# A change to a kernel

A Trainium2 kernel in raw Bass. Each change is traced through the code before it is run; then its result is given, and at the end why.

## The inputs

From the reference program:

~~~python
D_MODEL = 2048
BATCH = 1
SEQ = 512
DEPTH = 1
DEC_BATCH = 8
DEC_SEQ = 4
PAST_LEN = 4096
PAGE_SIZE = 128
MIX_WIDTH = D_MODEL
GROUP_WIDTH = MIX_WIDTH // 4
HEAD_DIM = 128
N_HEADS_GRP = GROUP_WIDTH // HEAD_DIM
CHUNK_A = 128
POOL_WINDOWS = (2, 4, 8, 16)
POOL_STATE = max(POOL_WINDOWS) - 1
MLSTM_CHUNK = 64
CONV_W = 3
D_FF = ((8 * D_MODEL // 3) + 127) // 128 * 128
N_MEM = 256
MEM_HEADS = 4
MEM_HEAD_DIM = 128
MEM_WIDTH = MEM_HEADS * MEM_HEAD_DIM
N_IN = 10 * GROUP_WIDTH + 2 * N_HEADS_GRP
EPS = 1e-6
kernel_name = 'hybrid_headgroup_decoder_step'
~~~

The reference program's inputs, by name, type and shape:

~~~text
x_prompt: float32 [1, 512, 2048]
x_sample: float32 [8, 4, 2048]
mem_prompt: float32 [1, 256, 2048]
state_pool: float32 [1, 8, 15, 512]
state_conv: float32 [1, 8, 2, 512]
state_mlstm_c: float32 [1, 8, 4, 128, 128]
state_mlstm_n: float32 [1, 8, 4, 128]
state_mlstm_m: float32 [1, 8, 4]
state_ffn_conv: float32 [1, 8, 2, 11008]
cache_mem_k: float32 [1, 8, 256, 4, 128]
cache_mem_v: float32 [1, 8, 256, 4, 128]
norm_mix: float32 [1, 2048]
w_in: float32 [1, 2048, 5128]
w_s: float32 [1, 4, 128, 128]
b_s: float32 [1, 4, 128]
w_pool: float32 [1, 4, 128, 128]
pool_scale: float32 [1, 512]
b_gate: float32 [1, 8]
mlstm_norm: float32 [1, 512]
w_dconv: float32 [1, 3, 512]
w_out: float32 [1, 2048, 2048]
mem_norm: float32 [1, 2048]
w_kv: float32 [1, 2048, 1024]
norm_cross: float32 [1, 2048]
w_q: float32 [1, 2048, 512]
w_o: float32 [1, 512, 2048]
norm_ffn: float32 [1, 2048]
w_up: float32 [1, 2048, 11008]
w_fconv: float32 [1, 3, 11008]
w_down: float32 [1, 5504, 2048]
final_norm: float32 [2048]
~~~

## The kernel

This version passes the check below. Parts that the changes do not touch are left out, as marked.

~~~python
from contextlib import ExitStack
import numpy as np
import concourse.bass as bass
from concourse import mybir
F32 = mybir.dt.float32
F32R = mybir.dt.float32r
ALU = mybir.AluOpType
ACT = mybir.ActivationFunctionType
AX = mybir.AxisListType
P = 128
D = 2048
KD = D // P
SEQ = 512
NB, NT = 8, 4
NS = NB * NT
T = SEQ + NS
TH = T // 2
H = 4
# ... lines 19 to 22 left out
JF = DFF // P
CH = SEQ // P
# ... lines 25 to 51 left out
C_ID, C_ONE, C_TRI = 0, P, 2 * P
C_STRI = 3 * P
C_BLK = C_STRI + NS
C_PF = C_BLK + NB
# ... lines 56 to 58 left out
N_CST = C_EPS + 2
V_MEM, V_MIX, V_CROSS, V_FFN, V_FIN = [KD * n for n in range(5)]
# ... lines 61 to 91 left out
        self.eng, self.sem, self.at = eng, sem, Index(0)
    def __call__(self, ins):
        ins.then_inc(self.sem, 1)
        self.at = self.at + 1
        self.eng.wait_ge(self.sem, self.at.value())
    def enter(self, reg, per, first=0):
        self.start, self.per = self.at.const, per
        self.at = Index(self.at.const - first * per, reg, per)
# ... lines 100 to 102 left out
        self.at = Index(self.start + times * self.per)
class Place:
    def __init__(self, at, spans):
        self.at, self.spans = at, [list(s) for s in spans]
    def take(self, name, shape, dt=F32):
        n = -(-int(np.prod(shape[1:])) * 4 // 32) * 32
        for s in self.spans:
            if s[1] - s[0] >= n:
                s[0] += n
                return self.at(name, s[0] - n, shape, dt)
        raise ValueError(f"no room for {name}")
def build(nc, ins, outs):
    ctx = ExitStack()
    with ctx:
# ... lines 117 to 119 left out
        def at(name, offset, shape, dt=F32):
            return nc.alloc_sbuf_tensor_at(name, shape, dt, offset=base + offset)
        ACT_B, UNIT_B = KD * T * 4, UB * P * 4
        R_X = 0
        R_AH = R_X + ACT_B
# ... lines 125 to 129 left out
        R_CST = R_WL + RING * UNIT_B
# ... lines 131 to 134 left out
        R_FREE = R_MKV + 2 * H * NM * 4
        R_END = (nc.sbuf_usable_end - base) // 32 * 32
# ... lines 137 to 153 left out
        cst = at("cst", R_CST, [P, N_CST])
# ... lines 155 to 163 left out
        mix = Place(at, [(R_X, R_AH), (R_FREE, R_END)])
        qkv = mix.take("qkv", [P, 3, T])
        rows = mix.take("rows", [P, 3, T])
        q_in = mix.take("q_in", [P, T])
        k_tok = mix.take("k_tok", [P, CH + 1, P])
        v_tok = mix.take("v_tok", [P, CH + 1, P + 1])
        q_sum = Place(at, [(R_SQA, R_MKV)])
        q_one = q_sum.take("q_one", [P, NB * NS])
        inter_t = q_sum.take("inter_t", [P, P])
        stack = q_sum.take("stack", [P, NS])
        dmat = mix.take("dmat", [P, CH, P])
        dmat_s = mix.take("dmat_s", [NS, NS])
        state = mix.take("state", [P, CH, P + 1])
        c_smp = mix.take("c_smp", [P, NB, P])
        n_smp = mix.take("n_smp", [P, H, NB])
        cols = mix.take("cols", [P, 2, CH + 1, H])
        nq = mix.take("nq", [P, NS])
        h_tmp = mix.take("h_tmp", [P, NS])
        va_t = mix.take("va_t", [P, T])
        va_tok = mix.take("va_tok", [P, CH + 1, P])
        bs_t = mix.take("bs_t", [P, T])
        ws_t = mix.take("ws_t", [P, P])
        wd_t = mix.take("wd_t", [NS, NS])
        wp_t = mix.take("wp_t", [P, P])
        pe1 = mix.take("pe1", [P, PEXT])
# ... lines 189 to 195 stand in the diff
        scan_s = [gt.take(f"scan_s{n}", [H, NB, 2 + NT]) for n in range(2)]
        f_row = gt.take("f_row", [H, T])
        b_row = gt.take("b_row", [H, T])
        a_row = gt.take("a_row", [H, T])
        m_row = gt.take("m_row", [H, T])
        w_row = gt.take("w_row", [H, T])
        r3 = gt.take("r3", [H, 3, T])
        m_prev = gt.take("m_prev", [H, CH])
        ms_in = gt.take("ms_in", [H, NB])
        q_t = at("q_t", R_FREE, [P, H, T])
        assert R_FREE + H * T * 4 <= R_END
        vc_t = at("vc_t", R_AH, [P, NB, MT, GW])
        assert NB * MT * GW * 4 + 2 * NB * NS * 4 <= ACT_B and MT * GW == H * NM
        R_O = R_AL + FREE_LO * T * 4
        o_hi = at("o_hi", R_O, [P, H, T], F32R)
        o_lo = at("o_lo", R_O + H * T * 4, [P, H, T], F32R)
        cross = Place(at, [(R_AL, R_O)])
        prob = [cross.take(f"prob{n}", [P, H, NM]) for n in range(2)]
        prob_t = [cross.take(f"prob_t{n}", [P, H * MT, P]) for n in range(2)]
        top = [cross.take(f"top{n}", [P, H]) for n in range(2)]
        neg_top = [cross.take(f"neg_top{n}", [P, H]) for n in range(2)]
# ... lines 217 to 232 left out
        ps_a = ctx.enter_context(nc.psum_tensor("ps_a", [P, 2, 512], F32))
        ps_b = ctx.enter_context(nc.psum_tensor("ps_b", [P, 2, 512], F32))
        b4, b5, b6, b7 = ps_a[:, 0, :], ps_a[:, 1, :], ps_b[:, 0, :], ps_b[:, 1, :]
# ... lines 236 to 273 left out
        g_cols = sem("g_cols")
# ... lines 275 to 284 left out
        k_copied = sem("k_copied")
        prods = sem("prods")
# ... lines 287 to 290 left out
        sums = sem("sums")
# ... lines 292 to 330 left out
        s_padded = sem("s_padded")
        s_attended = sem("s_attended")
        s_copied = sem("s_copied")
        s_flipped = sem("s_flipped")
        s_hi_done = sem("s_hi_done")
        s_lo_done = sem("s_lo_done")
        fs_in = sem("fs_in")
        g_conv = sem("g_conv")
        g_silu = sem("g_silu")
        h_prod = sem("h_prod")
        h_hi_done = sem("h_hi_done")
        h_lo_done = sem("h_lo_done")
        gained = sem("gained")
        y_done = sem("y_done")
        y_out = sem("y_out")
        stored = sem("stored")
        dve_order = sem("dve_order")
        wall, x_d = ins["wall"], ins["x"]
        scratch = nc.dram_tensor("gate_rows", (H, 3, T), F32, kind="Internal").ap()
        K_MEM, K_MIX, K_Y, K_CROSS, K_FFN = [KD * n for n in range(5)]
        S_MIX, S_CROSS, S_FFN, S_FIN = range(4)
# ... lines 352 to 357 stand in the diff
            return ap.rearrange("p (a b) -> p a b", a=2)
        def out_view(o):
            q = o.mod(2)
            return ps_out[:, 2 * q:2 * q + 2, 0:TH]
        def out_bank(o, n):
            return ps_out[:, 2 * o.mod(2) + n, :]
        def memory_bank(o):
            return ps_a[:, o - 4, 0:NM] if o in (4, 5) else ps_out[:, o % 4, 0:NM]
        def split_place(n):
            if n.reg is None and n.const >= U_LDN + RING:
                return l_hi[:, n.const - U_LDN - RING, :], l_lo[:, n.const - U_LDN - RING, :]
            return w_hi[:, n.mod(RING), :], w_lo[:, n.mod(RING), :]
        def last_bank(i):
            return ps_out[:, (2 * (O_LDN % 2) + i) % 4, 0:TH]
        def half(ap, n):
            return ap[:, n * TH:(n + 1) * TH]
        def smp(ap, before):
            return ap[:, before + SEQ:before + SEQ + NB * (before + NT)].rearrange("p (b t) -> p b t", t=before + NT)
        def by_smp(ap):
            return ap.rearrange("p (b t) -> p b t", t=NT)
        def eps(n=P):
            return cst[0:n, C_EPS:C_EPS + 1]
        block = ctx.enter_context(nc.Block())
        @block.sync
        def _(sp):
# ... lines 383 to 393 left out
            sp.dma_start(cst[:, :], ins["cst"]).then_inc(cst_in, 16)
# ... lines 395 to 418 left out
        def _(pool):
# ... lines 420 to 423 left out
            def squares(group, n):
                if group:
                    pool.wait_ge(ssq, group)
                for k in range(KD):
# ... lines 428 to 431 left out
                    else:
                        pool.wait_ge(sq_added, c)
                        nc.gpsimd.tensor_tensor(sq_sum[:, 0:n], sq_sum[:, 0:n], sq_tmp[:, c % 2, 0:n],
                                                ALU.add).then_inc(sq_added, 1)
# ... lines 436 to 447 left out
            pool.wait_ge(g_cols, 2)
            pool.dma_start(n_smp[:, :, :], ins["n_smp"]).then_inc(smp_in, 16)
            def head_loads(h, i):
                pool.dma_start(rows[:, :, :], scratch[h].partition_broadcast(P)).then_inc(rows_in, 16)
                pool.dma_start(c_smp[:, :, :], ins["c_smp"][h]).then_inc(c_in, 16)
# ... lines 453 to 458 left out
                nc.gpsimd.tensor_tensor(ws_t[:, :], ws_t[:, :], cst[:, C_TRI:C_TRI + P],
                                        ALU.mult).then_inc(ws_ready, 1)
                nc.gpsimd.tensor_tensor(wd_t[:, :], wd_t[:, :], cst[0:NS, C_STRI:C_STRI + NS],
# ... lines 462 to 464 left out
            def head_stores(h, i, last=False):
# ... lines 466 to 473 left out
                pool.dma_start(outs["c_s"][h], c_smp[:, :, :]).then_inc(c_out, 16)
# ... lines 475 to 513 left out
            for n in range(2):
                for k in range(KD - n):
# ... lines 516 to 519 left out
                    else:
                        pool.wait_ge(sq_added, c)
                        nc.gpsimd.tensor_tensor(half(sq_sum, n), half(sq_sum, n), sq_tmp[:, c % 2, 0:TH],
                                                ALU.add).then_inc(sq_added, 1)
# ... lines 524 to 530 left out
        def _(act):
            def split_hi(n):
# ... lines 533 to 538 left out
                nc.scalar.activation(split_place(n)[0], w_raw[:, s, :], ACT.Copy).then_inc(hi_ready, 1)
# ... lines 540 to 547 left out
            def rms_root(group, dst, n=T):
                act.wait_ge(ssq, group + 1)
                nc.scalar.activation(halves(dst), ps_b[:, :, 0:n // 2], ACT.Sqrt, bias=eps(),
                                     scale=1.0 / D).then_inc(root, 1)
            def act_chunks(u, src, dst, gain=None, before={}):
                for k in range(KD):
# ... lines 554 to 557 left out
                    scale = 1.0 if gain is None else vec[:, gain + k:gain + k + 1]
                    nc.scalar.activation(dst[:, k, :], src[:, k, :], ACT.Copy, scale=scale).then_inc(act_hi, 1)
# ... lines 560 to 564 left out
            for k in range(KD):
# ... lines 566 to 569 left out
                nc.scalar.activation(m_hi[:, k, :], m_raw[:, k, :], ACT.Copy,
                                     scale=vec[:, V_MEM + k:V_MEM + k + 1]).then_inc(act_hi, 1)
# ... lines 572 to 576 left out
            for o in range(1, 8):
# ... lines 578 to 581 left out
                if o == 4:
                    act.wait_ge(cst_in, 16)
                    act.wait_ge(mem_ssq, 1)
                    nc.scalar.activation(rstd_m, ps_b[:, 0, 0:NM], ACT.Sqrt, bias=eps(),
                                         scale=1.0 / D).then_inc(mem_root, 1)
                for k in range(done, min(done + 3, KD) if o > 1 else 0):
                    if k % 4 == 0:
                        act.wait_ge(x_in[k // 4], 16)
                    nc.scalar.activation(a_hi[:, k, :], x_t[:, k, :], ACT.Copy,
                                         scale=vec[:, V_MIX + k:V_MIX + k + 1]).then_inc(act_hi, 1)
# ... lines 592 to 598 left out
            for m in range(MT):
                nc.scalar.activation(mv_t[:, m, :], ps_a[:, m, :], ACT.Copy).then_inc(mv_ready, 1)
# ... lines 601 to 604 left out
                    nc.scalar.activation(y, y, ACT.Sigmoid).then_inc(o_gate, 1)
                else:
                    y = y_t[:, y_at("A", j - H), :]
                    nc.scalar.activation(y, y, ACT.Gelu_apprx_tanh).then_inc(u_act, 1)
            splits(Index(U_PRE))
            rms_root(S_MIX, rstd[:, :])
            act.wait_ge(f_ready, 1)
            nc.scalar.activation(m_row[:, :], f_row[:, :], ACT.Exp).then_inc(f_exp, 1)
            act.wait_ge(f_exp1, 1)
            nc.scalar.activation(w_row[:, :], m_row[:, :], ACT.Ln).then_inc(f_log, 1)
            for j in range(1, 5):
                splits(Index(U_PRE + 2 * j))
                o_or_u(j - 1)
            act.wait_ge(g_rows, 1)
            nc.scalar.activation(r3[:, 1, :], r3[:, 1, :], ACT.Exp, scale=-1.0).then_inc(g_exps, 1)
            nc.scalar.activation(r3[:, 2, :], w_row[:, :], ACT.Exp, scale=-1.0).then_inc(g_exps, 1)
            nc.scalar.activation(b_row[:, :], b_row[:, :], ACT.Exp).then_inc(g_exps, 1)
            for j in range(5, 8):
                splits(Index(U_PRE + 2 * j))
                o_or_u(j - 1)
            act.wait_ge(g_tr, 1)
# ... lines 626 to 632 stand in the diff
                def slot(j):
                    splits(Index(U_MIX + 2 * (j + PAN * h)))
                slot(0)
                slot(1)
                slot(2)
                slot(3)
                act.wait_ge(clamped, (i + 1).value())
                nc.scalar.activation(dmat[:, :, :], dmat[:, :, :], ACT.Exp).then_inc(decayed, 1)
                nc.scalar.activation(dmat_s[:, :], dmat_s[:, :], ACT.Exp).then_inc(decayed, 1)
                slot(4)
                act.wait_ge(tok_tr, (i + 1).value())
# ... lines 644 to 651 stand in the diff
                nc.scalar.activation(va_t[:, :], va_t[:, :], ACT.Gelu_apprx_tanh).then_inc(v_act, 1)
                slot(5)
                slot(6)
                act.wait_ge(h_ready, (i + 1).value())
                nc.scalar.activation(q_in[:, :], h_t, ACT.Square).then_inc(h_sq, 1)
                slot(7)
                act.wait_ge(va_tr, (i + 1).value())
                nc.scalar.activation(va_tok[:, 0:CH, :].rearrange("p c d -> p (c d)"), b4, ACT.Copy).then_inc(va_copied, 1)
                nc.scalar.activation(va_tok[0:NS, CH, :], b5[0:NS, 0:P], ACT.Copy).then_inc(va_copied, 1)
                nc.scalar.activation(q_in[:, 0:SEQ], b7, ACT.Sqrt, bias=eps(), scale=1.0 / P).then_inc(h_root, 1)
                nc.scalar.activation(q_in[:, SEQ:T], b6[:, 0:NS], ACT.Sqrt, bias=eps(), scale=1.0 / P).then_inc(h_root, 1)
            act.wait_ge(b_done, H - 1)
            act_chunks(U_OUT, y_t, a_hi, before={
                y_at("C", H - 1): lambda: act.wait_ge(c_done, H),
                y_at("D", H - 1): lambda: act.wait_ge(d_done, H),
                y_at("A", H - 1): lambda: act.wait_ge(a_done, H),
                y_at("B", H - 1): lambda: act.wait_ge(b_done, H)})
            def square_x(first, group, m):
                act.wait_ge(evacuated, (m + (first + 1)).value())
                c = m + group * KD
                act.wait_ge(sq_added, (c - 1).value())
# ... lines 673 to 687 left out
            def exps(i):
# ... lines 689 to 691 left out
                for h in range(H):
                    nc.scalar.activation(prob[i % 2][:, h, :], ps_score[i % 2][:, h // 2, h % 2 * NM:(h % 2 + 1) * NM],
                                         ACT.Exp, bias=neg_top[i % 2][:, h:h + 1], scale=SCALE,
                                         accum_out=p_sum[i % 2][:, h:h + 1]).then_inc(exped, 1)
            def exps_s():
                act.wait_ge(s_topped, 1)
                nc.scalar.activation(prob_s[:, :], ps_sscore, ACT.Exp, bias=s_neg[:, :], scale=SCALE,
                                     accum_out=s_sum[:, :]).then_inc(s_exped, 1)
            def turn_left(i):
# ... lines 701 to 703 left out
                nc.scalar.activation(prob_t[i % 2][:, 0:4, :], b6.rearrange("p (n t) -> p n t", n=4),
                                     ACT.Copy).then_inc(turn_a, 1)
            def out_hi(i):
                act.wait_ge(attended, i + 1)
                nc.scalar.activation(o_hi[:, :, P * i:P * i + P], ps_value[i % 2], ACT.Copy).then_inc(o_hi_done, 1)
# ... lines 709 to 719 left out
            nc.scalar.activation(o_tok[:, :], ps_svalue, ACT.Copy).then_inc(s_copied, 1)
# ... lines 721 to 724 left out
            nc.scalar.activation(o_hi[:, :, SEQ:T], ps_sflip.rearrange("p (h t) -> p h t", h=H), ACT.Copy)\
                .then_inc(s_hi_done, 1)
            for m in range(KD):
# ... lines 728 to 730 left out
                nc.scalar.activation(a_hi[:, m, :], x_t[:, m, :], ACT.Copy,
                                     scale=vec[:, V_FFN + m:V_FFN + m + 1]).then_inc(act_hi, 1)
            split_hi(Index(U_FFN + 2))
            split_hi(Index(U_FFN + 3))
            def hidden(u0, j, c, first):
# ... lines 736 to 743 left out
                nc.scalar.activation(h_hi[:, j, 0:SEQ], cv[0][:, 0:SEQ], ACT.Copy).then_inc(h_hi_done, 1)
                nc.scalar.activation(by_smp(h_hi[:, j, SEQ:T]), smp(cv[0], 2)[:, :, 0:NT], ACT.Copy).then_inc(h_hi_done, 1)
# ... lines 746 to 755 left out
            def final_root(n):
                act.wait_ge(ssq, S_FIN + n + 1)
                nc.scalar.activation(half(rstd, n), ps_b[:, n, 0:TH], ACT.Sqrt, bias=eps(), scale=1.0 / D).then_inc(root, 1)
            def final_square(i):
# ... lines 760 to 765 left out
                if n:
                    act.wait_ge(sq_done, c + 1)
                    nc.scalar.activation(x, x, ACT.Copy, scale=vec[:, V_FIN + m:V_FIN + m + 1]).then_inc(gained, 1)
# ... lines 769 to 779 left out
        def _(pe):
            def ident(n=P):
                return cst[0:n, C_ID:C_ID + n]
            def ones(n=P, m=P):
                return cst[0:n, C_ONE:C_ONE + m]
# ... lines 785 to 817 left out
            def sum_squares(group, n=T):
                pe.wait_ge(sq_added, (group + 1) * KD)
                for k in range(2):
                    m = nc.tensor.matmul(ps_b[:, k, 0:n // 2], ones(), sq_sum[:, k * n // 2:(k + 1) * n // 2],
                                         start=True, stop=True)
                m.then_inc(ssq, 1)
            def keep_warm(n):
                for _ in range(n):
                    nc.tensor.matmul(b4[:, 0:P], ident(), ones(), start=True, stop=True)
# ... lines 827 to 845 left out
            def memory_squares(first):
                for k in range(first, first + KD // 2):
                    pe.wait_ge(mem_sq, k + 1)
                    m = nc.tensor.matmul(ps_b[:, 0, 0:NM], ones(), m_sq[:, k, :], start=k == 0, stop=k == KD - 1)
                if first:
                    m.then_inc(mem_ssq, 1)
            pe.wait_ge(warm_in, 1)
            for _ in range(WARM_FIRST):
                nc.tensor.matmul(b4[:, 0:P], sq_tmp[:, 0, 0:P], sq_tmp[:, 0, P:2 * P], start=True, stop=True)
            memory_output(0, chunk_waits(K_MEM))
            memory_output(1)
            pe.wait_ge(cst_in, 16)
            memory_output(2, between=lambda: memory_squares(0))
            memory_output(3, between=lambda: memory_squares(KD // 2))
            for o in range(4, 8):
                memory_output(o)
            output(Index(O_GATE), Index(U_GATE), a_hi, a_lo, wait_chunk=chunk_waits(K_MIX))
            pe.wait_ge(evacuated, O_MEM + 8)
            for h in range(H):
                for m in range(MT):
                    t = nc.tensor.transpose(ps_a[:, m, P * h:P * h + P], vt_mem[:, h, P * m:P * m + P], ident())
            t.then_inc(mv_tr, 1)
            def gates_by_token():
# ... lines 869 to 878 stand in the diff
                    output(i.times(PAN) + (O_MIX + j), i.times(2 * PAN) + (U_MIX + 2 * j), a_hi, a_lo)
                slot(0)
                slot(1)
                slot(2)
                slot(3)
                pe.wait_ge(evacuated, (i.times(PAN) + O_MIX + 3).value())
                for c in range(CH):
                    nc.tensor.transpose(b4[:, P * c:P * c + P], qkv[:, 1, P * c:P * c + P], ident())
# ... lines 887 to 894 stand in the diff
                pe.wait_ge(prods, (i + 1).value())
                pe.wait_ge(c_in, (i + 1).times(16).value())
                for b in range(NB):
                    j = b % 4
                    m = nc.tensor.matmul(b5[NS * j:NS * j + NS, P:2 * P], q_one[:, NS * b:NS * b + NS], c_smp[:, b, :],
                                         start=b < 4, stop=b >= 4)
                m.then_inc(inter, 1)
                pe.wait_ge(k_copied, (i + 1).times(CH + 1).value())
                for c in range(CH):
# ... lines 904 to 911 stand in the diff
                nc.tensor.matmul(b5[:, 0:NS], v_tok[0:NS, CH, 0:P], dmat_s[:, :], start=False, stop=True).then_inc(updates, 1)
                slot(5)
                pe.wait_ge(chained, (i.times(2) + 1).value())
                for c in range(CH):
                    m = nc.tensor.matmul(b4[:, P * c:P * c + P], v_tok[:, c, 0:P], dmat[:, c, :],
                                         start=True, stop=c == 0)
                    if c:
# ... lines 919 to 925 stand in the diff
                nc.tensor.matmul(b7, ones(), q_in[:, 0:SEQ], start=True, stop=True)
                nc.tensor.matmul(b6[:, 0:NS], ones(), q_in[:, SEQ:T], start=True, stop=True)
                pe.wait_ge(v_act, (i + 1).value())
                for c in range(CH):
                    nc.tensor.transpose(b4[:, P * c:P * c + P], va_t[:, P * c:P * c + P], ident())
                nc.tensor.transpose(b5[0:NS, 0:P], va_t[:, SEQ:T], ident()).then_inc(va_tr, 1)
                slot(7)
                pe.wait_ge(va_copied, (i + 1).times(2).value())
                pe.wait_ge(ws_ready, (i + 1).times(2).value())
                for c in range(CH):
                    nc.tensor.matmul(b4[:, P * c:P * c + P], va_tok[:, c, :], ws_t[:, :], start=True, stop=True)
                nc.tensor.matmul(b5[:, 0:NS], va_tok[0:NS, CH, :], wd_t[:, :], start=True, stop=True)
                pe.wait_ge(h_root, (i + 1).times(2).value())
                pe.wait_ge(pooled, (i + 1).value())
                pe.wait_ge(wp_in, (i + 1).times(16).value())
                nc.tensor.matmul(b6[:, 0:TH], wp_t[:, :], y_t[:, y_at("B", h), 0:TH], start=True, stop=True)
                nc.tensor.matmul(b7[:, 0:TH], wp_t[:, :], y_t[:, y_at("B", h), TH:T], start=True, stop=True).then_inc(mixed, 1)
            def token_squares():
                pe.wait_ge(mem_root, 1)
                sum_squares(S_MIX)
            for j in range(2 * H):
# ... lines 947 to 980 left out
            def turn_s():
                pe.wait_ge(s_normed, 1)
                for m in range(MT):
                    t = nc.tensor.transpose(ps_sturn[:, P * m:P * m + P], prob_s[:, P * m:P * m + P], ident())
# ... lines 985 to 993 left out
            def turn(i):
# ... lines 995 to 998 left out
                for h in range(H):
                    for m in range(MT):
                        n = h * MT + m
                        t = nc.tensor.transpose(ps_b[:, n // 4, n % 4 * P:n % 4 * P + P],
                                                prob[i % 2][:, h, P * m:P * m + P], ident())
# ... lines 1004 to 1036 left out
            nc.tensor.transpose(ps_sflip, o_tok[:, :], ident()).then_inc(s_flipped, 1)
# ... lines 1038 to 1110 left out
            def final_sum(n):
                pe.wait_ge(sq_added, (S_FIN + n + 1) * KD - n)
                m = nc.tensor.matmul(ps_b[:, n, 0:TH], ones(), half(sq_sum, n), start=True, stop=n == 0)
                if n:
                    c = (S_FIN + n + 1) * KD - 1
                    pe.wait_ge(sq_done, c + 1)
                    m = nc.tensor.matmul(ps_b[:, n, 0:TH], ones(), sq_tmp[:, c % 2, 0:TH], start=False, stop=True)
# ... lines 1118 to 1131 left out
        def _(dve):
            tt, ts, stt = nc.vector.tensor_tensor, nc.vector.tensor_scalar, nc.vector.scalar_tensor_tensor
            copy = nc.vector.tensor_copy
# ... lines 1135 to 1143 left out
            def chunk_lo(count, dst, src, hi, gain=None):
# ... lines 1145 to 1147 left out
                else:
                    stt(dst, src, vec[:, gain:gain + 1], hi, ALU.mult, ALU.subtract).then_inc(act_lo, 1)
# ... lines 1150 to 1165 left out
            def add_to_x(o, m):
                tt(halves(x_t[:, m, :]), out_view(o), halves(x_t[:, m, :]), ALU.add).then_inc(evacuated, 1)
            def conv3(dst, src, taps):
                n = CEXT - 2
                link(ts(dst[:, 0:n], src[:, 0:n], taps(0), None, ALU.mult))
                link(stt(dst[:, 0:n], src[:, 1:n + 1], taps(1), dst[:, 0:n], ALU.mult, ALU.add))
                return stt(dst[:, 0:n], src[:, 2:n + 2], taps(2), dst[:, 0:n], ALU.mult, ALU.add)
# ... lines 1173 to 1202 left out
            def token_square(k):
                c = S_MIX * KD + k
                dve.wait_ge(sq_done, c + 1)
                if k == 0:
                    copy(sq_sum[:, :], sq_tmp[:, c % 2, :]).then_inc(sq_added, 1)
                else:
                    dve.wait_ge(sq_added, c)
                    tt(sq_sum[:, :], sq_sum[:, :], sq_tmp[:, c % 2, :], ALU.add).then_inc(sq_added, 1)
# ... lines 1211 to 1219 left out
            def by_chunk(row):
                return row.rearrange("p (c t) -> p c t", t=P)
            SHIFTS_P, SHIFTS_S = [1 << n for n in range(7)], [1, 2]
            def gates_1():
# ... lines 1224 to 1229 left out
                link(ts(gate[:, :], gate[:, :], vec[:, V_BG:V_BG + 1], None, ALU.add))
                link(copy(b_row[:, :], gate[32:32 + H, :]))
                stt(f_row[:, :], b_row[:, :], -1.0, b_row[:, :], ALU.mult, ALU.min).then_inc(f_ready, 1)
                dve.wait_ge(f_exp, 1)
                ts(m_row[:, :], m_row[:, :], 1.0, None, ALU.add).then_inc(f_exp1, 1)
            def gates_2():
                dve.wait_ge(f_log, 1)
                lp, ls = scan_p[0][:, :, P // 2:], scan_s[0][:, :, 2:]
                stt(lp, by_chunk(b_row[:, 0:SEQ]), 0.0, by_chunk(w_row[:, 0:SEQ]), ALU.min, ALU.subtract)
                link(stt(ls, by_smp(b_row[:, SEQ:T]), 0.0, by_smp(w_row[:, SEQ:T]), ALU.min, ALU.subtract))
                bp = scan(scan_p, P // 2, SHIFTS_P, ALU.add)
                bs = scan(scan_s, 2, SHIFTS_S, ALU.add)
                copy(by_chunk(b_row[:, 0:SEQ]), bp)
                link(copy(by_smp(b_row[:, SEQ:T]), bs))
                link(tt(a_row[:, :], gate[0:H, :], b_row[:, :], ALU.subtract))
            def gates_3():
# ... lines 1246 to 1249 left out
                copy(scan_p[0][:, :, P // 2:], by_chunk(a_row[:, 0:SEQ]))
                link(copy(scan_s[0][:, :, 2:], by_smp(a_row[:, SEQ:T])))
# ... lines 1252 to 1254 left out
                for c in range(CH):
                    t1 = P * c + P
                    link(ts(m_row[:, P * c:t1], top_p[:, c, :], m_prev[:, c:c + 1], None, ALU.max))
                    if c < CH - 1:
                        link(tt(m_prev[:, c + 1:c + 2], b_row[:, t1 - 1:t1], m_row[:, t1 - 1:t1], ALU.add))
                dve.wait_ge(smp_in, 16)
                link(tt(by_smp(m_row[:, SEQ:T]), top_s, ms_in[:, :].unsqueeze(2).broadcast_to([H, NB, NT]), ALU.max))
            def gates_4():
                m_p, m_s = by_chunk(m_row[:, 0:SEQ]), by_smp(m_row[:, SEQ:T])
                ts(r3[:, 0, :], m_row[:, :], -1.0, None, ALU.mult)
                tt(by_chunk(r3[:, 1, 0:SEQ]), m_p, m_prev[:, :].unsqueeze(2).broadcast_to([H, CH, P]), ALU.subtract)
                tt(by_smp(r3[:, 1, SEQ:T]), m_s, ms_in[:, :].unsqueeze(2).broadcast_to([H, NB, NT]), ALU.subtract)
                link(tt(w_row[:, :], b_row[:, :], m_row[:, :], ALU.add))
                tt(by_chunk(b_row[:, 0:SEQ]), by_chunk(a_row[:, 0:SEQ]), m_p[:, :, P - 1:P].broadcast_to([H, CH, P]),
                   ALU.subtract)
                tt(by_smp(b_row[:, SEQ:T]), by_smp(a_row[:, SEQ:T]), m_s[:, :, NT - 1:NT].broadcast_to([H, NB, NT]),
# ... lines 1271 to 1285 left out
            dve.wait_ge(g_cols, 2)
# ... lines 1287 to 1290 left out
            def head(h, i, last=False):
# ... lines 1292 to 1295 left out
                def col(t, n):
                    return t[:, bass.ds(h + n, 1)]
                splits(u_(0))
                evac(o_(0), u_(0) + 1, qkv[:, 0, :])
                splits(u_(1))
                summed(u_(1) + 1)
                stt(halves(qkv[:, 1, :]), out_view(o_(1)), SCALE, halves(rstd[:, :]), ALU.mult, ALU.mult)\
                    .then_inc(evacuated, 1)
                splits(u_(2))
                evac(o_(2), u_(2) + 1, qkv[:, 2, :])
                dve.wait_ge(evacuated, (o_(2) + 1).value())
                dve.wait_ge(rows_in, (i + 1).times(16).value())
                link(tt(q_in[:, :], qkv[:, 0, :], rows[:, 1, :], ALU.mult))
                tt(by_smp(nq[:, :]), by_smp(q_in[:, SEQ:T]),
                   n_smp[:, h, :].unsqueeze(2).broadcast_to([P, NB, NT]), ALU.mult)
                far = (NB - 1) * (NS + NT)
                copy(q_one[:, 0:far].rearrange("p (b x) -> p b x", x=NS + NT)[:, :, 0:NT], by_smp(q_in[:, SEQ:T - NT]))
                copy(q_one[:, far:far + NT], q_in[:, T - NT:T])
                for c in range(CH):
                    ts(dmat[:, c, :], rows[:, 0, P * c:P * c + P], cols[:, 0, c, bass.ds(h, 1)], 0.0, ALU.add, ALU.min)
                ts(dmat_s[:, :], rows[0:NS, 0, SEQ:T], cols[0:NS, 0, CH, bass.ds(h, 1)], 0.0, ALU.add, ALU.min)\
                    .then_inc(clamped, 1)
                splits(u_(3))
                evac(o_(3), u_(3) + 1, va_t[:, :])
                splits(u_(4))
                dve.wait_ge(tok_tr, (i + 1).value())
                copy(v_tok[:, 0:CH, 0:P], b5.rearrange("p (c d) -> p c d", d=P))
                dve.wait_ge(decayed, (i + 1).times(2).value())
                link(tt(dmat[:, :, :].rearrange("p c t -> p (c t)"), b7, dmat[:, :, :].rearrange("p c t -> p (c t)"),
# ... lines 1325 to 1339 stand in the diff
                fac = [cst[:, bass.ds(h * 4 + (C_PF + k), 1)] for k in range(4)]
                y_b = y_t[:, y_at("B", h), :]
                t_p, t_s = qkv[:, 1, 0:PST + SEQ], rows[:, 0, 0:NB * (PST + NT)].rearrange("p (b t) -> p b t", b=NB)
                e_p, e_s = pe2[:, 0:PST + SEQ], smp(pe2, PST)
                link(stt(pe2[:, 1:PEXT], pe1[:, 0:PEXT - 1], fac[0], pe1[:, 1:PEXT], ALU.mult, ALU.add))
                stt(t_p[:, 3:], e_p[:, 1:PST + SEQ - 2], fac[1], e_p[:, 3:], ALU.mult, ALU.add)
                link(stt(t_s[:, :, 3:], e_s[:, :, 1:PST + NT - 2], fac[1], e_s[:, :, 3:], ALU.mult, ALU.add))
                stt(e_p[:, 7:], t_p[:, 3:PST + SEQ - 4], fac[2], t_p[:, 7:], ALU.mult, ALU.add)
                link(stt(e_s[:, :, 7:], t_s[:, :, 3:PST + NT - 4], fac[2], t_s[:, :, 7:], ALU.mult, ALU.add))
                stt(y_b[:, 0:SEQ], e_p[:, 7:PST + SEQ - 8], fac[3], e_p[:, PST:], ALU.mult, ALU.add)
                link(stt(by_smp(y_b[:, SEQ:T]), e_s[:, :, 7:PST + NT - 8], fac[3], e_s[:, :, PST:], ALU.mult, ALU.add))
                inv = cst[:, bass.ds(h * (PST + 1) + C_INV, PST)]
                link(tt(y_b[:, 0:PST], y_b[:, 0:PST], inv, ALU.mult))
                tt(y_b[:, 0:PST], y_b[:, 0:PST], pe1[:, PST:2 * PST], ALU.subtract)
                stt(y_b[:, PST:SEQ], y_b[:, PST:SEQ], col(cst, C_PW), pe1[:, 2 * PST:PST + SEQ], ALU.mult, ALU.subtract)
                stt(by_smp(y_b[:, SEQ:T]), by_smp(y_b[:, SEQ:T]), col(cst, C_PW), smp(pe1, PST)[:, :, PST:],
                    ALU.mult, ALU.subtract).then_inc(pooled, 1)
                splits(u_(5))
                dve.wait_ge(updates, (i + 1).value())
                link(copy(state[:, 0, :], update(0)))
                for c in range(1, CH):
                    dec = rows[:, 1, P * c + P - 1:P * c + P]
# ... lines 1362 to 1368 stand in the diff
                copy(den_t[:, 0:P], dmat[:, 0, :])
                for c in range(1, CH):
                    m = stt(den_t[:, P * c:P * c + P], q_in[:, P * c:P * c + P], state[:, c - 1, P:P + 1], dmat[:, c, :],
                            ALU.mult, ALU.add)
                m.then_inc(chained, 1)
                y_d = y_t[:, y_at("D", h), :]
                evac(o_(5), u_(5) + 1, y_d)
                splits(u_(6))
                dve.wait_ge(sums, (i + 1).value())
                stt(q_in[:, 0:SEQ], b7, -1.0, rows[:, 2, 0:SEQ], ALU.mult, ALU.max)
                link(stt(q_in[:, SEQ:T], b5[:, 64:64 + NS], -1.0, rows[:, 2, SEQ:T], ALU.mult, ALU.max))
                tt(q_in[:, 0:SEQ], b7, q_in[:, 0:SEQ], ALU.max)
                link(tt(q_in[:, SEQ:T], b5[:, 64:64 + NS], q_in[:, SEQ:T], ALU.max))
                link(nc.vector.reciprocal(q_in[:, :], q_in[:, :]))
                tt(h_t[:, 0:SEQ], b4, q_in[:, 0:SEQ], ALU.mult)
# ... lines 1384 to 1390 stand in the diff
                evac_ext(o_(6), u_(6) + 1, dx_e, 2)
                tt(dx_e[:, 2:2 + SEQ], dx_e[:, 2:2 + SEQ], y_d[:, 0:SEQ], ALU.mult)
                link(tt(smp(dx_e, 2)[:, :, 2:], smp(dx_e, 2)[:, :, 2:], by_smp(y_d[:, SEQ:T]), ALU.mult))
                link(conv3(dcv, dx_e, lambda k: vec[:, bass.ds(h * 3 + (V_DC + k), 1)]))
                splits(u_(7))
                y_c = y_t[:, y_at("C", h), :]
                dve.wait_ge(h_root, (i + 1).times(2).value())
                link(nc.vector.reciprocal(q_in[:, :], q_in[:, :]))
                link(tt(h_t, h_t, q_in[:, :], ALU.mult))
                stt(y_c, h_t, col(vec, V_MN), y_c, ALU.mult, ALU.mult).then_inc(c_done, 1)
                if last:
                    dve.wait_ge(b_done, H - 1)
                    for k in range(y_at("C", h) + 1):
                        if k == y_at("C", h):
                            dve.wait_ge(c_done, H)
                        mix_lo(k)
                evac(o_(7), u_(7) + 1, y_d)
                dve.wait_ge(evacuated, (o_(7) + 1).value())
                tt(y_d[:, 0:SEQ], y_d[:, 0:SEQ], dcv[:, 0:SEQ], ALU.mult)
                tt(by_smp(y_d[:, SEQ:T]), by_smp(y_d[:, SEQ:T]), smp(dcv, 2)[:, :, 0:NT], ALU.mult).then_inc(d_done, 1)
                dve.wait_ge(mixed, (i + 1).value())
                dve.wait_ge(a_in, (i + 1).times(48).value())
                y_a = y_t[:, y_at("A", h), :]
                tt(va_t[:, 0:SEQ], b4, bs_t[:, 0:SEQ], ALU.add)
                link(tt(h_tmp[:, :], b5[:, 0:NS], bs_t[:, SEQ:T], ALU.add))
                tt(y_a[:, 0:SEQ], va_t[:, 0:SEQ], y_a[:, 0:SEQ], ALU.mult)
                tt(y_a[:, SEQ:T], h_tmp[:, :], y_a[:, SEQ:T], ALU.mult).then_inc(a_done, 1)
                if last:
                    dve.wait_ge(d_done, H)
                    mix_lo(y_at("D", h))
                ts(halves(y_b), ps_b[:, :, 0:TH], col(vec, V_PS), None, ALU.mult).then_inc(b_done, 1)
# ... lines 1422 to 1427 stand in the diff
            dve.wait_ge(u_act, H)
            dve.wait_ge(o_gate, H)
            for h in range(H - 1):
                head(h, Index(h))
            head(H - 1, Index(H - 1), last=True)
            dve.wait_ge(b_done, H)
            mix_lo(y_at("B", H - 1))
            splits(Index(U_OUT))
            def out_proj(j, split=True):
                if split:
                    splits(j.times(2) + U_OUT)
                summed(j.times(2) + (U_OUT + 1))
                add_to_x(j + O_OUT, j.value())
            dve.wait_ge(x_back[0], 16)
            out_proj(Index(0), split=False)
            out_proj(Index(1))
            for n in range(1, 4):
                dve.wait_ge(x_back[n], 16)
            for m in range(2, KD - 2):
                out_proj(Index(m))
            out_proj(Index(KD - 2))
            splits(Index(U_OUT + 2 * (KD - 1)))
# ... lines 1450 to 1461 left out
            def tops(i):
                dve.wait_ge(scored, i + 1)
                link(nc.vector.tensor_reduce(top[i % 2][:, :], ps_score[i % 2].rearrange("p a (h m) -> p (a h) m", m=NM),
                                             AX.X, ALU.max))
                ts(neg_top[i % 2][:, :], top[i % 2][:, :], -SCALE, None, ALU.mult).then_inc(topped, 1)
            def over_sum(i):
                dve.wait_ge(exped, H * (i + 1))
                link(nc.vector.reciprocal(p_inv[i % 2][:, :], p_sum[i % 2][:, :]))
                tt(prob[i % 2][:, :, :], prob[i % 2][:, :, :], p_inv[i % 2][:, :].unsqueeze(2).broadcast_to([P, H, NM]),
# ... lines 1471 to 1474 left out
            for k in range(2):
                two = q_t[:, 2 * k:2 * k + 2, :]
                copy(q_pad[k][:, :, 0:far].rearrange("p h (b x) -> p h b x", x=NS + NT)[:, :, :, 0:NT],
                     two[:, :, SEQ:T - NT].rearrange("p h (b t) -> p h b t", t=NT))
                m = copy(q_pad[k][:, :, far:far + NT], two[:, :, T - NT:T])
            m.then_inc(pad_ready, 1)
            def turn_right(i):
# ... lines 1482 to 1484 left out
                copy(prob_t[i % 2][:, 4:8, :], b7.rearrange("p (n t) -> p n t", n=4)).then_inc(turn_v, 1)
# ... lines 1486 to 1493 left out
            link(nc.vector.tensor_reduce(s_top[:, :], ps_sscore, AX.X, ALU.max))
# ... lines 1495 to 1505 left out
            copy(p_pad[:, :, :].rearrange("p n (b x) -> p n b x", x=NS + NT)[:, :, :, 0:NT],
# ... lines 1507 to 1572 left out
            def final_norm(n, k):
                y = half(x_t[:, k, :], n)
                stt(y, y, vec[:, V_FIN + k:V_FIN + k + 1], half(rstd, n), ALU.mult, ALU.mult).then_inc(y_done, 1)
            normed_y = 0
            for i in range(2 * KD):
# ... lines 1578 to 1582 left out
                tt(x, last_bank(i), x, ALU.add).then_inc(evacuated, 1)
# ... lines 1584 to 1592 left out
            for k, end in Y_PARTS[1]:
                y = x_t[:, k:end, TH:T]
                tt(y, y, half(rstd, 1).unsqueeze(1).broadcast_to([P, end - k, TH]), ALU.mult).then_inc(y_done, end - k)
def weight_units(i):
    def cols(w, a):
# ... lines 1598 to 1603 left out
    at = 0
# ... lines 1605 to 1608 left out
    for n in range(8):
        put(panel(cols(i["w_kv"][0], P * n)))
# ... lines 1611 to 1614 left out
    for part in (6, 0):
        for h in range(H):
            put(panel(cols(w_in, part * GW + P * h)))
    for h in range(H):
        for part in (3, 4, 5, 1, 2, 8, 9, 7):
            put(panel(cols(w_in, part * GW + P * h)))
    w_out = i["w_out"][0].reshape(4, H, P, D)[["ABCD".index(x) for x in MIXERS]].swapaxes(0, 1).reshape(D, D)
    for m in range(KD):
        put(panel(cols(w_out, P * m)))
    for m in range(H):
        put(panel(cols(i["w_q"][0], P * m)))
    for m in range(0, KD, 2):
        put(panel(np.concatenate([cols(w_o, P * m), cols(w_o, P * m + P)])))
    for c0 in range(0, JF, GRP):
        n = min(GRP, JF - c0)
        for c in range(c0, c0 + n):
            put(panel(cols(w_up, P * c)))
            put(panel(cols(w_up, DFF + P * c)))
        rows = w_down[P * c0:P * (c0 + n)]
        if n == GRP:
            for m in range(KD):
                put(panel(cols(rows, P * m)))
        else:
            for m in range(0, KD, 2):
                two = np.concatenate([cols(rows, P * m), cols(rows, P * m + P)])
# ... lines 1640 to 1642 left out
def constants():
    c = np.zeros((P, N_CST), np.float32)
    c[:, C_ID:C_ID + P] = np.eye(P)
    c[:, C_ONE:C_ONE + P] = 1
    c[:, C_TRI:C_TRI + P] = np.triu(np.ones((P, P)))
    for b in range(NB):
        s = slice(NT * b, NT * b + NT)
        c[s, C_STRI + NT * b:C_STRI + NT * b + NT] = np.triu(np.ones((NT, NT)))
        c[s, C_BLK + b] = 1
# ... lines 1652 to 1665 left out
    for at, name in ((V_MEM, "mem_norm"), (V_MIX, "norm_mix"), (V_CROSS, "norm_cross"), (V_FFN, "norm_ffn")):
# ... lines 1667 to 1674 left out
def laid_out(i):
# ... lines 1676 to 1679 left out
    for b in range(NB):
        s = slice(NT * b, NT * b + NT)
# ... lines 1682 to 1685 left out
    pair = by_feature(up).reshape(P, 2, JF, NB, 2).transpose(0, 2, 1, 3, 4).reshape(P, 2 * JF, 2 * NB)
    taps = by_feature(i["w_fconv"][0]).reshape(P, 2, JF, 3).transpose(0, 2, 1, 3).reshape(P, 2 * JF, 3)
    heads = lambda a: a.reshape(NB, -1, H, P).transpose(2, 3, 0, 1)
    return {
# ... lines 1690 to 1692 left out
        "cst": constants(),
# ... lines 1694 to 1696 left out
        "c_smp": i["state_mlstm_c"][0].transpose(1, 3, 0, 2),
# ... lines 1698 to 1705 left out
        "ffn_st": pair,
# ... lines 1707 to 1743 left out
~~~

## The check

Each version is built for the chip and then run in the instruction-level simulator with its race detector on. The run must end, and the outputs must be finite and agree with the reference within bounds. A version can fail by a data race, a semaphore race, a deadlock, NaN or inf, wrong values, a read of memory that it has not written, or a refusal by the build. The simulator fills memory that was never written with NaN and refuses most reads of bytes that still belong to an earlier tile.

## Change 1, to the kernel above

~~~diff
--- before.py
+++ after.py
@@ -189,7 +189,10 @@
         pe2 = mix.take("pe2", [P, PEXT])
         dx_e, dcv = pe1[:, 0:CEXT], pe2[:, 0:CEXT]
         den_t, h_t = qkv[:, 1, 0:SEQ], qkv[:, 1, :]
-        vws = [qkv[:, 2, 0:4 * P], qkv[:, 0, 0:4 * P]]
+        vws = qkv[:, 2, 0:2 * P]
+        RT = P // NS
+        own_two = mix.take("own_two", [P, RT, 2])
+        own = mix.take("own", [P, 2])
         gt = Place(at, [(R_X + 3 * T * 4, R_AH)])
         gate = gt.take("gate", [P, T])
         scan_p = [gt.take(f"scan_p{n}", [H, CH, P // 2 + P]) for n in range(2)]
@@ -352,6 +355,8 @@
         def update(c):
             return b4[:, (P + 1) * c:(P + 1) * c + P + 1] if c < CH - 1 else b7[:, 0:P + 1]
         N_AT = P + 4
+        def pair(j):
+            return b6[:, 0:2 * P] if j % 2 == 0 else b5[:, 2 * P:4 * P]
         def y_at(mixer, h):
             return h * 4 + MIXERS.index(mixer)
         def halves(ap):
@@ -626,7 +631,7 @@
             act.wait_ge(rows_out, 32)
             by_tok = b4[:, 0:2 * (CH + 1) * H].rearrange("p (q c h) -> p q c h", q=2, h=H)
             nc.scalar.activation(cols[:, :, 0:CH, :], by_tok[:, :, 0:CH, :], ACT.Copy).then_inc(g_cols, 1)
-            nc.scalar.activation(cols[0:NS, :, CH, :], by_tok[0:NS, :, CH, :], ACT.Copy).then_inc(g_cols, 1)
+            nc.scalar.activation(cols[:, :, CH, :], by_tok[:, :, CH, :], ACT.Copy).then_inc(g_cols, 1)
             o_or_u(7)
             for h in range(H):
                 i = Index(h)
@@ -644,8 +649,8 @@
                 for c in range(CH):
                     nc.scalar.activation(k_tok[:, c, :], b4[:, P * c:P * c + P], ACT.Copy,
                                          scale=cols[:, 1, c, bass.ds(h, 1)]).then_inc(k_copied, 1)
-                nc.scalar.activation(k_tok[0:NS, CH, :], b6[0:NS, 0:P], ACT.Copy,
-                                     scale=cols[0:NS, 1, CH, bass.ds(h, 1)]).then_inc(k_copied, 1)
+                nc.scalar.activation(k_tok[:, CH, :], b6[:, 0:P], ACT.Copy,
+                                     scale=cols[:, 1, CH, bass.ds(h, 1)]).then_inc(k_copied, 1)
                 act.wait_ge(inter, (i + 1).value())
                 nc.scalar.activation(inter_t[:, :], b5[:, P:2 * P], ACT.Copy).then_inc(inter_in, 1)
                 act.wait_ge(evacuated, (i.times(PAN) + O_MIX + 4).value())
@@ -869,10 +874,12 @@
                 pe.wait_ge(g_exps, 3)
                 pe.wait_ge(mv_ready, MT)
                 for q, row in enumerate((a_row, b_row)):
-                    for c in range(CH + 1):
-                        r = P if c < CH else NS
+                    for c in range(CH):
                         n = (q * (CH + 1) + c) * H
-                        t = nc.tensor.transpose(b4[0:r, n:n + H], row[:, P * c:P * c + r], ident(H))
+                        nc.tensor.transpose(b4[:, n:n + H], row[:, P * c:P * c + P], ident(H))
+                    n = (q * (CH + 1) + CH) * H
+                    for j in range(RT):
+                        t = nc.tensor.matmul(b4[NS * j:NS * j + NS, n:n + H], row[:, SEQ:T], ident(H), start=True, stop=True)
                 t.then_inc(g_tr, 1)
             def head(h, i):
                 def slot(j):
@@ -887,8 +894,10 @@
                     nc.tensor.transpose(b5[:, P * c:P * c + P], qkv[:, 2, P * c:P * c + P], ident())
                     nc.tensor.matmul(b7[:, P * c:P * c + P], qkv[:, 1, P * c:P * c + P], qkv[:, 0, P * c:P * c + P],
                                      start=True, stop=True)
-                nc.tensor.transpose(b6[0:NS, 0:P], qkv[:, 1, SEQ:T], ident())
-                nc.tensor.transpose(b6[0:NS, P:2 * P], qkv[:, 2, SEQ:T], ident())
+                for j in range(RT):
+                    nc.tensor.matmul(b6[NS * j:NS * j + NS, 0:P], qkv[:, 1, SEQ:T], ident(), start=True, stop=True)
+                for j in range(RT):
+                    nc.tensor.matmul(b6[NS * j:NS * j + NS, P:2 * P], qkv[:, 2, SEQ:T], ident(), start=True, stop=True)
                 nc.tensor.matmul(b6[0:NS, 2 * P:2 * P + NS], qkv[:, 1, SEQ:T], qkv[:, 0, SEQ:T],
                                  start=True, stop=True).then_inc(tok_tr, 1)
                 slot(4)
@@ -904,8 +913,10 @@
                     nc.tensor.matmul(update(c), k_tok[:, c, :], v_tok[:, c, :], start=True, stop=True)
                 nc.tensor.matmul(b7[:, N_AT:N_AT + NB], k_tok[0:NS, CH, :], cst[0:NS, C_BLK:C_BLK + NB],
                                  start=True, stop=True)
-                nc.tensor.matmul(b6, k_tok[0:NS, CH, :], vws[0][0:NS, :], start=True, stop=True)
                 pe.wait_ge(inter_in, (i + 1).value())
+                for j in range(2):
+                    r = slice(NS * j, NS * j + NS)
+                    nc.tensor.matmul(pair(j), k_tok[r, CH, :], vws[r, :], start=True, stop=True)
                 nc.tensor.matmul(b5[:, 64:64 + NS], ones(NS), dmat_s[:, :], start=True, stop=False)
                 nc.tensor.matmul(b5[:, 64:64 + NS], ones(), nq[:, :], start=False, stop=True)
                 nc.tensor.matmul(b5[:, 0:NS], inter_t[:, :], stack[:, :], start=True, stop=False)
@@ -919,7 +930,10 @@
                         m = nc.tensor.matmul(b4[:, P * c:P * c + P], state[:, c - 1, 0:P], q_in[:, P * c:P * c + P],
                                              start=False, stop=True)
                 nc.tensor.matmul(b7, ones(), den_t, start=True, stop=True)
-                nc.tensor.matmul(b6, k_tok[0:NS, CH, :], vws[1][0:NS, :], start=True, stop=True).then_inc(sums, 1)
+                for j in range(2, RT):
+                    r = slice(NS * j, NS * j + NS)
+                    m = nc.tensor.matmul(pair(j), k_tok[r, CH, :], vws[r, :], start=True, stop=True)
+                m.then_inc(sums, 1)
                 slot(6)
                 pe.wait_ge(h_sq, (i + 1).value())
                 pe.wait_ge(chained, (i + 1).times(2).value())
@@ -1325,15 +1339,11 @@
                         ALU.mult))
                 tt(dmat[:, :, :], dmat[:, :, :], cst[:, C_TRI:C_TRI + P].unsqueeze(1).broadcast_to([P, CH, P]), ALU.mult)
                 dve.wait_ge(k_copied, (i + 1).times(CH + 1).value())
-                copy(v_tok[0:NS, CH, 0:P], b6[0:NS, P:2 * P])
+                copy(v_tok[:, CH, 0:P], b6[:, P:2 * P])
                 link(tt(dmat_s[:, :], b6[0:NS, 2 * P:2 * P + NS], dmat_s[:, :], ALU.mult))
                 tt(dmat_s[:, :], dmat_s[:, :], cst[0:NS, C_STRI:C_STRI + NS], ALU.mult)
-                for k in range(2):
-                    blk = cst[0:NS, C_BLK + 4 * k:C_BLK + 4 * k + 4]
-                    m = tt(vws[k][0:NS, :].rearrange("p (b d) -> p b d", d=P),
-                           v_tok[0:NS, CH, 0:P].unsqueeze(1).broadcast_to([NS, 4, P]),
-                           blk.unsqueeze(2).broadcast_to([NS, 4, P]), ALU.mult)
-                m.then_inc(prods, 1)
+                tt(vws.rearrange("p (b d) -> p b d", d=P), v_tok[:, CH, 0:P].unsqueeze(1).broadcast_to([P, 2, P]),
+                   own[:, :].unsqueeze(2).broadcast_to([P, 2, P]), ALU.mult).then_inc(prods, 1)
                 link(nc.vector.memset(pe1[:, 0:PST], 0.0))
                 evac_ext(o_(4), u_(4) + 1, pe1, PST)
                 dve.wait_ge(ext_in, (i + 1).times(16).value())
@@ -1362,7 +1372,7 @@
                     link(stt(state[:, c, :], state[:, c - 1, :], dec, update(c), ALU.mult, ALU.add))
                 for b in range(NB // 2):
                     dec = rows[:, 1, SEQ + NT * b + NT - 1:SEQ + NT * b + NT]
-                    stt(c_smp[:, b, :], c_smp[:, b, :], dec, b6[:, P * b:P * b + P], ALU.mult, ALU.add)
+                    stt(c_smp[:, b, :], c_smp[:, b, :], dec, pair(b // 2)[:, P * (b % 2):P * (b % 2) + P], ALU.mult, ALU.add)
                 n_new = n_smp[:, h, :]
                 link(tt(n_new, n_new, by_smp(rows[:, 1, SEQ:T])[:, :, NT - 1], ALU.mult))
                 tt(n_new, b7[:, N_AT:N_AT + NB], n_new, ALU.add)
@@ -1384,7 +1394,7 @@
                 tt(h_t[:, SEQ:T], b5[:, 0:NS], q_in[:, SEQ:T], ALU.mult).then_inc(h_ready, 1)
                 for b in range(NB // 2, NB):
                     dec = rows[:, 1, SEQ + NT * b + NT - 1:SEQ + NT * b + NT]
-                    m = stt(c_smp[:, b, :], c_smp[:, b, :], dec, b6[:, P * (b - 4):P * (b - 4) + P], ALU.mult, ALU.add)
+                    m = stt(c_smp[:, b, :], c_smp[:, b, :], dec, pair(b // 2)[:, P * (b % 2):P * (b % 2) + P], ALU.mult, ALU.add)
                 m.then_inc(chained, 1)
                 dve.wait_ge(conv_in, (i + 1).times(16).value())
                 link(nc.vector.memset(dx_e[:, 0:2], 0.0))
@@ -1422,6 +1432,10 @@
                 if last:
                     dve.wait_ge(a_done, H)
                     mix_lo(y_at("A", h))
+            link(nc.vector.tensor_reduce(own_two[:, :, :], cst[:, C_ID:C_ID + 40 * RT]
+                                         .rearrange("p (j x) -> p j x", x=40)[:, :, 0:2 * NT]
+                                         .rearrange("p j (s r) -> p j s r", r=NT), AX.X, ALU.add))
+            link(nc.vector.tensor_reduce(own[:, :], own_two[:, :, :].rearrange("p j s -> p s j"), AX.X, ALU.add))
             nc.vector.memset(v_tok[:, 0:CH, P:P + 1], 1.0)
             link(nc.vector.memset(q_one[:, :], 0.0))
             nc.vector.tensor_reduce(stack[:, :], cst[:, C_ID:C_ID + P].rearrange("p (j t) -> p t j", t=NS), AX.X, ALU.add)
~~~

### Trace

1. Hunks in order.
- Allocation: `vws` becomes `qkv[:, 2, 0:256]`; RT = 4; new SBUF tiles `own_two` [128,4,2] and `own` [128,2].
- `pair(j)`: `b6[:, 0:256]` for even j, `b5[:, 256:512]` for odd j.
- ScalarE: `cols[:, :, CH, :]` and `k_tok[:, CH, :]` copied on 128 partitions instead of 32.
- TensorE gates: the sample transpose becomes four matmuls into quadrants 0 to 3 of b4.
- TensorE head: the sample k and v transposes become 4 + 4 matmuls into the quadrants of b6.
- TensorE updates: matmuls j = 0, 1 into `pair(j)`, moved below `wait_ge(inter_in)`; j = 2, 3 later, the last carrying `sums`.
- VectorE: `v_tok[:, CH, 0:P]` copied on 128 partitions; one `tt` builds `vws` from `own`; the `c_smp` updates read `pair(b // 2)`.
- VectorE: two reduces build `own` before the head loop.

2. Space: `own_two` takes 32 bytes and `own` 8 rounded up to 32, so 64 more per partition. The span totals rest on lines left out and cannot be formed.

3. Is `own` the right mask, written before use? `cst[:, 0:160]` splits as j = 0..3 with stride 40, columns 40j..40j+7; the largest is 127, inside the identity. `own_two[p, j, s]` is 1 when p lies in 40j+4s..40j+4s+3. For p = 32j + t this means t in 8j+4s..8j+4s+3, the tokens of sample 2j+s. Ranges 0-7, 40-47, 80-87, 120-127 fall in quadrants 0, 1, 2, 3. Both reduces are `link`ed, so `own` is complete before head 0 reads it. The mix span starts at R_X or R_FREE; the lines that retire the earlier users of those bytes are left out.

4. Replicated gate columns: `row[:, SEQ:T]` is [4, 32] as stationary operand, `ident(H)` [4, 4] moving, output [32, 4] at partitions 32j, columns 16..19 (q = 0) and 36..39 (q = 1). Each is a single start-and-stop matmul, so clearing written-bits loses no data. `g_tr` sits on the last; the Trainium skill, TensorE page, states that matmuls complete in program order. All 128 partitions of `by_tok[:, :, CH, :]` are written before the widened copy.

5. Replicated k and v: outputs `b6[32j:32j+32, 0:128]` and `[128:256]`, contraction over 128 rows, different column tiles. `tok_tr` follows them. ScalarE reads `b6[:, 0:P]`, and VectorE reads `b6[:, P:2P]` only after `wait_ge(k_copied, (i+1)*5)`, which covers all five copies. The two readers of b6 are kept apart by that wait.

6. `vws` write: it reads `v_tok[:, CH, 0:P]`, written by the `copy` three instructions earlier; `link(tt(dmat_s...))` lies between, with a wait on a later VectorE instruction. `qkv[:, 2, :]` was last read by TensorE before `tok_tr`, which VectorE has waited on. `prods` still rises by 1 per head. Inputs both start at partition 0. Closed.

7. Values: `k_tok[r, CH, :]` [32, 128] times `vws[r, :]` [32, 256] gives, in column block s, the sum over tokens of sample 2j+s. VectorE reads `pair(b // 2)[:, 128*(b % 2):...]`: b = 0, 1 from j = 0, b = 3 from j = 1 block 1, b = 7 from j = 3 block 1. The mapping agrees.

8. Cross-engine order on b5 and b6, first pair. `pair(0)` overwrites `b6[:, 0:256]`: VectorE's reads precede `prods`, ScalarE's precede `k_copied`, and TensorE waits on both. `pair(1)` writes bank b5: ScalarE's read of `b5[:, P:2P]` is covered by `wait_ge(inter_in, i+1)`, now placed above it; VectorE's `copy(v_tok[:, 0:CH, 0:P], b5...)` precedes `prods`. Second pair: `wait_ge(chained, 2i+1)` follows the b = 0..3 updates in VectorE order, for i = 0 value 1, for i = 3 value 7. These accesses are ordered.

9. Written-bits in b5, first group: `pair(1)` is start-and-stop; later starts at columns 64..95 and 0..31 clear bits, not data. The group on `b5[:, 0:NS]` opens and closes back to back before `updates`. `pair(3)` comes after both groups are closed and leaves columns 0..95 intact for the reads after `sums`.

10. Two TensorE writes into one bank from different row tiles? The Trainium skill, PSUM page, states that different row tiles may not access one bank at the same time, that software must synchronise them, and that such writes raised the collision error. Row tile follows the start partition of the operands. Sequence in head 0:
- `matmul(b7[:, N_AT...], k_tok[0:NS...])`: rows 0-31, bank b7;
- `pair(0)`: rows 0-31, bank b6;
- `pair(1)`: rows 32-63, bank b5, all four quadrants, columns 256..511;
- `matmul(b5[:, 64:64 + NS], ones(NS), dmat_s[:, :])`: rows 0-31, bank b5, all four quadrants.
The alternation in `pair` keeps j = 0 and j = 1 in separate banks. But the instruction directly after `pair(1)` uses row tile 0 with a 32-row contraction and writes bank b5, the same bank and quadrants that row tile 32 is writing. No wait stands between them; `wait_ge(inter_in)` is now above both. The TensorE page states that matmuls in distinct row groups run concurrently, starting a few nanoseconds apart; `pair(1)` streams 256 columns, so the two overlap. Disjoint columns do not help, since the rule is per bank and quadrant. Before the change, no operand in this group started at a partition other than 0. This is an unordered pair of writes into one bank.

11. The second group: `matmul(b7, ones(), den_t)` uses all rows; j = 2 uses rows 64-95 into b6, j = 3 rows 96-127 into b5. Banks differ between the two. The previous row-tile-0 write into b6 is `pair(0)` and into b5 the `updates` matmul, both behind `wait_ge(chained, 2i+1)`. The matmuls of `slot(6)` that follow are left out. No conflict is shown here.

12. After `h_ready`: VectorE reads b5 for b = 6, 7, where it formerly read only b6. TensorE's next b5 write, `transpose(b5[0:NS, 0:P], va_t...)`, is behind `wait_ge(chained, (i+1)*2)`, raised by the b = 7 update. That wait keeps the reads ahead of the transpose.

13. Legality: outputs at partitions 0, 32, 64, 96 and operands at the same starts are the tile positions the TensorE page lists. The passing `inter` matmul writes at partition 96; an input at partition 96 is new, and both operands of j = 3 start there, as the rule demands. Each `stt` has one PSUM tensor input.

14. Weighing: masks, values, counts and cross-engine order hold. The one fault found is step 10, `pair(1)` from row tile 32 followed with no wait by the row-tile-0 matmul into bank b5. It arises from program order in head 0 and in every head, not from a particular schedule. A refusal for space or tile position is possible but not shown by printed lines. The forecast is a PSUM bank conflict reported as a data race, with a pass as the alternative if that pair is not flagged.

Verdict before the run: it fails with a data race (chance of passing: 35 in 100).

### Result

The version failed with a data race.

~~~text
PsumBankConflict: PSUM bank conflict (core 0): PE WRITE(ps_a) and the earlier PE WRITE(ps_a) both use PSUM bank 5, partitions 0-31, and nothing orders them: the earlier instruction is PE instruction #1815 and engine PE is only synchronized with PE instructions through #1808. PSUM collision: two Tensor Engine matmuls from different row tiles (stationary operands at SBUF partitions 32 and 0, tiling mode 32x128) write the same PSUM bank quadrant (partitions 0-127 and 0-127) without ordering. The PE array runs different row tiles of one tiling mode concurrently; on trn2 this is NRT error 1004 (PSUM_COLLISION) at 4 or more fp32 columns per matmul and silently wrong sums at 1-2 columns.
Prior Instruction I-4612 :  PE Matmult out=[dt.float32@ps_a_set+768:[[1024, 128], [1, 256]]] in=[dt.float32@qkv_73_set+53312:[[1632, 32], [1, 256]], dt.float32@k_tok_76_set+20992:[[640, 32], [1, 128]]] start_tensor_calc=True stop_tensor_calc=True tile_size=(32, 128) tile_position=(32, 0) 
Current Instruction I-4613 :  PE Matmult out=[dt.float32@ps_a_set+576:[[1024, 128], [1, 32]]] in=[dt.float32@dmat_s_82_set:[[32, 32], [1, 32]], dt.float32@cst_65_set+128:[[510, 32], [1, 128]]] start_tensor_calc=True stop_tensor_calc=False tile_size=(32, 128) tile_position=(0, 0) 
~~~

## Trying a fix

Step 10 found this fault: the earlier write in PSUM bank 5 is `pair(1)`, stationary at partition 32 (I-4612); the current one is `ones(NS)` with `dmat_s` at partition 0 (I-4613). A completion wait between them is missing; the other row-tile pairs have one.

~~~diff
--- before.py
+++ after.py
@@ -276,4 +276,5 @@
         g_tr = sem("g_tr")
         g_cols = sem("g_cols")
+        pair_done = sem("pair_done")
         smp_in = sem("smp_in")
         rows_in = sem("rows_in")
@@ -917,5 +918,7 @@
                 for j in range(2):
                     r = slice(NS * j, NS * j + NS)
-                    nc.tensor.matmul(pair(j), k_tok[r, CH, :], vws[r, :], start=True, stop=True)
+                    m = nc.tensor.matmul(pair(j), k_tok[r, CH, :], vws[r, :], start=True, stop=True)
+                m.then_inc(pair_done, 1)
+                pe.wait_ge(pair_done, (i + 1).value())
                 nc.tensor.matmul(b5[:, 64:64 + NS], ones(NS), dmat_s[:, :], start=True, stop=False)
                 nc.tensor.matmul(b5[:, 64:64 + NS], ones(), nq[:, :], start=False, stop=True)
~~~

The increment sits on `pair(1)` and rises once per head, so the wait for `i + 1` holds the row-tile-0 write into bank 5 until row tile 32 has finished. Later reuse of banks 5 and 6 is behind `chained`. The wait depends only on earlier TensorE work, so it adds no cycle. Remaining risks are one more semaphore against the left-out total, and a fault in the second group that the first stop hid; a pass is more likely. Chance of passing: 84 in 100.

The patched version passed the check.

The run confirms that the wait on `pair_done` orders the two writes in bank 5, and that the second group, with operands at partitions 64 and 96, brings no further fault; the patched version was not run on a chip. The statement before the run that the other row-tile pairs have a wait was too broad: the later matmul of `v_tok[0:NS, CH, 0:P]` with `dmat_s` is also a row-tile-0 write into bank 5, and no completion wait stood between `pair(1)` and it either, though two matmuls over all rows come between. The new wait stands above it as well. The patch cures the fault. It gives up the overlap between `pair(1)` and the matmuls that follow it, and takes one more semaphore. The replicated rows, masks and banks of the change all stay.

## Why change 1 failed

The Trainium skill's PSUM page gives the rule: matmuls from different row tiles of one tiling mode must not write one bank and quadrant without synchronisation. Queue order on TensorE is not enough.

The original kernel kept to it because every operand in this group started at partition 0.

A chip would be harmed: that page reports error 1004 at 4 or more fp32 columns per matmul, and these two write 256 and 32.

The trace in hindsight. Step 10 decided the case, down to the pair of instructions that the message reports. Its list ends at the first row-tile-0 write after `pair(1)` and leaves out the later one, `v_tok[0:NS, CH, 0:P]` with `dmat_s`, in the same bank.

The results settle doubts of steps 2, 13 and 14: the build accepted the 64 added bytes and the operands that start at partition 96. Step 3 (earlier users of the bytes of `own`) and step 11 (the matmuls of `slot(6)`) rested on left-out lines. The failing run stopped before the second group of step 11. The patched version runs that group with its banks as the change placed them, and passes. The trace named no second fault, and none appeared.

To carry over. When a change starts a matmul's operands at partition 32, 64 or 96, list the row tile and PSUM bank of every matmul between the surrounding waits that show the earlier matmuls complete, old neighbours included. Two row tiles of one tiling mode that would write one bank quadrant need another bank or quadrant for one of them, or, between the two, a wait on the completion of the earlier write or an explicit drain; disjoint columns do not separate them.
